# A change to a kernel

A Trainium2 kernel in raw Bass. Each change is traced through the code before it is run; then its result is given, and at the end why.

## The inputs

From the reference program:

~~~python
D_MODEL = 2048
BATCH = 1
SEQ = 512
DEPTH = 1
CHUNK = 64
Q_BLOCK = 128
EPS = 1e-6
ATT_HEADS = 8
ATT_KV_HEADS = 2
HEAD_DIM = 128
ATT_WIDTH = ATT_HEADS * HEAD_DIM
KV_WIDTH = ATT_KV_HEADS * HEAD_DIM
IDX_HEADS = 16
IDX_DIM = 64
INDEX_TOPK = 256
ROPE_THETA = 500000.0
ROPE_FRACTION = 4
SSM_GROUP_CH = 16
SSM_GROUPS = 32
SSM_WIDTH = SSM_GROUPS * SSM_GROUP_CH
SSM_STATE = 64
DT_MIN = 0.001
DT_MAX = 0.1
N_BRANCH = 2
SPLITS = (ATT_WIDTH, KV_WIDTH, KV_WIDTH, ATT_WIDTH,
          IDX_HEADS * IDX_DIM, IDX_DIM, IDX_HEADS,
          SSM_WIDTH, SSM_WIDTH,
          N_BRANCH * D_MODEL)
IN_WIDTH = sum(SPLITS)
kernel_name = "hybrid_dsa_s5_gated_merge"
_drawn_inputs = setup_inputs
def setup_inputs(seed: int = 0) -> dict:
    key = jax.random.key(seed)
    ks = jax.random.split(key, 20)
    f32 = jnp.float32
    def nrm(k, shape, scale):
        return jax.random.normal(k, shape, f32) * scale
    x = jax.random.normal(ks[0], (BATCH, SEQ, D_MODEL), f32)
    offset = jax.random.randint(ks[1], (BATCH, 1), 0, 4096, dtype=jnp.int32)
    positions = offset + jnp.arange(SEQ, dtype=jnp.int32)[None, :]
    g_norm = 1.0 + nrm(ks[2], (DEPTH, D_MODEL), 0.01)
    w_in = nrm(ks[3], (DEPTH, D_MODEL, IN_WIDTH), D_MODEL ** -0.5)
    b_merge = nrm(ks[4], (DEPTH, N_BRANCH * D_MODEL), 0.01)
    a_re = -0.5 + nrm(ks[5], (DEPTH, SSM_GROUPS, SSM_STATE), 0.01)
    a_im = (math.pi * jnp.arange(SSM_STATE, dtype=f32))[None, None, :] + nrm(ks[6], (DEPTH, SSM_GROUPS, SSM_STATE), 0.01)
    log_dt = jax.random.uniform(ks[7], (DEPTH, SSM_GROUPS), f32, math.log(DT_MIN), math.log(DT_MAX))
    ssm_b_re = nrm(ks[8], (DEPTH, SSM_GROUPS, SSM_STATE, SSM_GROUP_CH), (2 * SSM_GROUP_CH) ** -0.5)
    ssm_b_im = nrm(ks[9], (DEPTH, SSM_GROUPS, SSM_STATE, SSM_GROUP_CH), (2 * SSM_GROUP_CH) ** -0.5)
    ssm_c_re = nrm(ks[10], (DEPTH, SSM_GROUPS, SSM_GROUP_CH, SSM_STATE), SSM_STATE ** -0.5)
    ssm_c_im = nrm(ks[11], (DEPTH, SSM_GROUPS, SSM_GROUP_CH, SSM_STATE), SSM_STATE ** -0.5)
    ssm_d = nrm(ks[12], (DEPTH, SSM_GROUPS, SSM_GROUP_CH), 1.0)
    w_glu = nrm(ks[13], (DEPTH, SSM_WIDTH, SSM_WIDTH), SSM_WIDTH ** -0.5)
    b_glu = nrm(ks[14], (DEPTH, SSM_WIDTH), 0.01)
    w_att_out = nrm(ks[15], (DEPTH, ATT_WIDTH, D_MODEL), ATT_WIDTH ** -0.5)
    w_ssm_out = nrm(ks[16], (DEPTH, SSM_WIDTH, D_MODEL), SSM_WIDTH ** -0.5)
    w_out = nrm(ks[17], (DEPTH, D_MODEL, D_MODEL), D_MODEL ** -0.5)
    g_final = 1.0 + nrm(ks[18], (D_MODEL,), 0.01)
    return {"x": x, "positions": positions, "g_norm": g_norm, "w_in": w_in, "b_merge": b_merge,
            "a_re": a_re, "a_im": a_im, "log_dt": log_dt, "ssm_b_re": ssm_b_re, "ssm_b_im": ssm_b_im,
            "ssm_c_re": ssm_c_re, "ssm_c_im": ssm_c_im, "ssm_d": ssm_d, "w_glu": w_glu, "b_glu": b_glu,
            "w_att_out": w_att_out, "w_ssm_out": w_ssm_out, "w_out": w_out, "g_final": g_final}
def setup_inputs(seed=0):
    import zlib
    import numpy as np
    out = dict(_drawn_inputs(seed))
    spreads = {}
    factors = {'g_norm': 8.0,
     'b_merge': 42.529,
     'a_re': 64.0,
     'a_im': 48.168,
     'log_dt': 49.48,
     'ssm_b_re': 64.0,
     'ssm_b_im': 64.0,
     'ssm_c_re': 64.0,
     'ssm_c_im': 64.0,
     'b_glu': 64.0,
     'g_final': 32.297}
    for name, (base, spread) in spreads.items():
        noise = np.random.default_rng([zlib.crc32(name.encode()), seed]).standard_normal(out[name].shape)
        drawn = base * np.exp(spread * noise) if base else spread * noise
        out[name] = __import__('jax').numpy.asarray(drawn.astype(out[name].dtype))
    for name, factor in factors.items():
        out[name] = (out[name] * factor).astype(out[name].dtype)
    return out
~~~

## The kernel

This version passes the check below. Parts that the changes do not touch are left out, as marked.

~~~python
from contextlib import ExitStack
import concourse.bass as bass
import numpy as np
from concourse import mybir
F32 = mybir.dt.float32
F32R = mybir.dt.float32r
I32 = mybir.dt.int32
ALU = mybir.AluOpType
ACT = mybir.ActivationFunctionType
AX_X = mybir.AxisListType.X
P = 128
SEQ = 512
D = 2048
TOK = SEQ // P
KD = D // P
# ... lines 16 to 18 left out
IDX_HEADS, IDX_DIM, TOPK, CHUNK = 16, 64, 128, 64
THETA = 500000.0
GROUPS, GCH, STATE = 32, 16, 64
SSM_W = GROUPS * GCH
PAIRS = GROUPS // 2
QUADS = PAIRS // 4
WIDTHS = (ATT_W, KV_W, KV_W, ATT_W, IDX_HEADS * IDX_DIM, IDX_DIM, IDX_HEADS, SSM_W, SSM_W, 2 * D)
COL_Q, COL_K, COL_V, COL_AG, COL_QI, COL_KI, COL_WI, COL_U, COL_SG, COL_MERGE = (
# ... lines 27 to 32 stand in the diff
ROUND = 1.5 * 2.0 ** 23
# ... lines 34 to 36 left out
SEGMENTS = [("kidx", 1, 1), ("qidx", 8, 1), ("k", 2, 1), ("v", 2, 1), ("q", 8, 1), ("attgate", 8, 1), ("u", 4, 1),
            ("attout", 8, 2), ("merge0", 16, 1), ("ssmgate", 4, 1), ("glu", 1, 4), ("merge1_first", 2, 1),
            ("ssmout", 4, 4), ("merge1", 14, 1), ("out", 16, 1)]
EARLY = 2
PER_UNIT = {name: k for name, _, k in SEGMENTS}
UNIT0, TILE0 = {}, {}
_u = _t = 0
for _name, _n, _k in SEGMENTS:
    UNIT0[_name], TILE0[_name] = _u, _t
    _u, _t = _u + _n, _t + _n * _k
ITEMS_PER_UNIT = 4
ATT_STEPS = {("attgate", 6): range(0, 5), ("attgate", 7): range(5, 10),
# ... lines 49 to 51 left out
    for _ in range(3):
# ... lines 53 to 60 left out
    half = HD // 8
# ... lines 62 to 64 left out
    half = IDX_DIM // 8
# ... lines 66 to 71 left out
    parity = (row[:, None] // GCH) % 2 == (row[None, :] // STATE)
    return {"c_cols": freq, "c_ident": np.eye(P, dtype=np.float32), "c_parity": parity.astype(np.float32)}
def hybrid_kernel(nc, x, positions, g_norm, w_in, b_merge, a_re, a_im, log_dt, b_re, b_im, c_re, c_im, d_skip,
                  w_glu, b_glu, w_att_out, w_ssm_out, w_out, g_final, c_cols, c_ident, c_parity, out):
    w_in_v = w_in[0].rearrange("(k p) n -> p k n", p=P)
    w_att_v = w_att_out[0].rearrange("(k p) n -> p k n", p=P)
    w_ssm_v = w_ssm_out[0].rearrange("(k p) n -> p k n", p=P)
    w_glu_v = w_glu[0].rearrange("(k p) n -> p k n", p=P)
    w_out_v = w_out[0].rearrange("(k p) n -> p k n", p=P)
    x_v = x[0].rearrange("(t p) d -> t p d", p=P)
    out_v = out[0].rearrange("(t p) d -> t p d", p=P)
    with ExitStack() as ctx:
        base = -(-nc.sbuf_base // 32) * 32
        cursor = [base]
        def region(size):
            at = cursor[0]
            cursor[0] += size
            return at
        def at(name, offset, shape, dt=F32):
            return nc.alloc_sbuf_tensor_at(name, [P] + shape, dt, offset=offset)
# ... lines 92 to 100 stand in the diff
        g_cols = at("g_cols", region(160), [40])
        small = at("small", region(KB), [256])
        par = at("par", region(18 * 64), [18, PAIRS])
# ... lines 104 to 106 left out
        def take(name, shape, dt=F32):
            size = int(np.prod(shape)) * 4
            here = o[0]
# ... lines 110 to 127 left out
        ya = at("ya", r1, [KD, SEQ])
# ... lines 129 to 145 left out
        parity = take("parity", [P])
# ... lines 147 to 178 left out
        gate = at("gate", r4, [2, SEQ])
# ... lines 180 to 183 left out
        banks = [ctx.enter_context(nc.psum_tensor(f"bank{i}", [P, 512], F32)) for i in range(8)]
# ... lines 185 to 193 stand in the diff
        rstd_ready = sem("rstd_ready")
        rms_done, h_turned, h_high, h_low = (sem(n) for n in ("rms_done", "h_turned", "h_high", "h_low"))
        h_ready = sem("h_ready")
        v_step, a_step = sem("v_step"), sem("a_step")
        ang_ready, table_done = sem("ang_ready"), sem("table_done")
        kidx_ready = sem("kidx_ready")
# ... lines 200 to 209 left out
        gate_ready, gate_used = sem("gate_ready"), sem("gate_used")
        s_ready, g_ready, m_high, m_low = sem("s_ready"), sem("g_ready"), sem("m_high"), sem("m_low")
# ... lines 212 to 218 left out
        def tiles_through(u):
            for name, n, k in reversed(SEGMENTS):
                if u >= UNIT0[name]:
                    return TILE0[name] + (u - UNIT0[name] + 1) * k
            return 0
        def q_parts(h):
            i = h // 2
# ... lines 226 to 252 stand in the diff
            for t in range(1, TOK):
                sp.dma_start(xt[:, t, :], x_v[t]).then_inc(x_loaded[t], 16)
            n0 = IDX_DIM + IDX_HEADS
            sp.dma_start(w_raw[:, 0, 0:KD * n0].rearrange("p (k n) -> p k n", k=KD),
# ... lines 257 to 293 stand in the diff
                        sp.dma_start(res[:, t, :], x_v[t]).then_inc(res_loaded, 16)
                    sp.wait_ge(m_low, KD)
                    sp.dma_start(g_last[:, :], g_final.rearrange("(a d) -> a d", a=1).to_broadcast([P, D])
                                 ).then_inc(gf_loaded, 16)
            for t in range(TOK):
                sp.wait_ge(final_done, t + 1)
                sp.dma_start(out_v[t][:, 0:V_COLS], res[:, t, 0:V_COLS]).then_inc(stored, 16)
                sp.wait_ge(final_rest_done, t + 1)
                sp.dma_start(out_v[t][:, V_COLS:D], res[:, t, V_COLS:D]).then_inc(stored, 16)
            sp.wait_ge(stored, 2 * 16 * TOK)
        @block.gpsimd
        def _(pool):
            pool.wait_ge(g_loaded, 16)
# ... lines 307 to 343 stand in the diff
                if t:
                    pool.wait_ge(final_rest_done, t)
                pool.tensor_tensor(rest[:, :], res[:, t, V_COLS:D], g_last[:, V_COLS:D], ALU.mult).then_inc(rest_ready, 1)
        @block.tensor
        def _(pe):
# ... lines 349 to 365 left out
            h_hi = [act_hi[:, k, :] for k in range(KD)]
            h_lo = [act_lo[:, k, :] for k in range(KD)]
# ... lines 368 to 379 stand in the diff
                        out_ap = stream_bank[parity][:, 0:x_hi[0].shape[-1]]
                        product(out_ap, terms, x_hi, x_lo, between).then_inc(tile_done, 1)
                return body
# ... lines 383 to 395 left out
            pe.wait_ge(split_done, 1)
            width = IDX_DIM + IDX_HEADS
            product_high_first(stream_bank[0][0:width, :],
                               [(w_hi[:, 0, k * width:(k + 1) * width], w_lo[:, 0, k * width:(k + 1) * width], k)
                                for k in range(KD)], h_hi, h_lo).then_inc(tile_done, 1)
# ... lines 401 to 417 stand in the diff
                if n == 0:
# ... lines 419 to 429 left out
            for name, count in (("k", 2), ("v", 2), ("q", 8)):
# ... lines 431 to 437 stand in the diff
                        pe.wait_ge(wv_ready, 1)
                        pe.wait_ge(tile_free, TILE0["v"] + KV_HEADS)
# ... lines 440 to 445 left out
            def attention_step(s):
# ... lines 447 to 465 left out
                if s >= 3:
# ... lines 467 to 471 left out
                    for k in range(b + 1):
                        last = nc.tensor.matmul(sum_bank[i % 2][:, 0:P], v_tok[:, k, (h // 4) * HD:(h // 4 + 1) * HD],
# ... lines 474 to 493 stand in the diff
                    nc.tensor.transpose(pair_bank[r][:, q * P:(q + 1) * P],
                                        b_blk[:, r, q, :, :, :].rearrange("p a b c -> p (a b c)"), ident[:, :])
# ... lines 496 to 502 stand in the diff
                if q >= 2 and jj == 0:
# ... lines 504 to 522 left out
            for n in range(PAIRS + QUADS):
                name, i = ("merge0", n) if n < PAIRS else ("ssmgate", n - PAIRS)
                if 1 <= n <= PAIRS:
# ... lines 526 to 540 stand in the diff
                    pe.wait_ge(split_done, u + 1)
# ... lines 542 to 544 left out
                    steps = [(k, t, n) for k in ks for t in (1, 2, 3, 0) for n in range(2)]
                    if c == 7:
                        steps = [(k, t, n) for t in range(TOK) for n in range(2) for k in ks]
                    for k, t, n in steps:
                        if half == 0 and (k, t, n) == (0, 0, 0):
                            pe.wait_ge(tile_free, TILE0["out"])
                        if half == 1 and k == 0:
                            pe.wait_ge(bank_taken, 2 * t + n + 1)
# ... lines 553 to 559 stand in the diff
                        last = nc.tensor.matmul(out_ap, ml, w_hi[:, slot, w], start=False, stop=(k == KD - 1))
                        if k == KD - 1 and (t, n) != (TOK - 1, 1):
                            last.then_inc(bank_done, 1)
                    last.then_inc(tile_done, 1)
        @block.scalar
        def _(act):
            count = [0]
            def link(ins):
# ... lines 568 to 573 stand in the diff
# ... lines 574 to 581 left out
            for t in range(TOK):
                if t + 1 < TOK:
                    rms_of(t + 1)
                for kq in range(4):
                    n = 4 * t + kq
# ... lines 587 to 592 stand in the diff
                                 ACT.Copy).then_inc(tile_free, 1)
            for w in range(2):
# ... lines 595 to 597 left out
# ... lines 598 to 603 stand in the diff
            for i in range(1, 8):
# ... lines 605 to 610 stand in the diff
                    act.dma_start(par[rows, 0, :], a_re[0].rearrange("(j g) p -> g p j", g=2)[g]).then_inc(par_loaded, 16)
                    act.dma_start(par[rows, 1, :], a_im[0].rearrange("(j g) p -> g p j", g=2)[g]).then_inc(par_loaded, 16)
                    act.dma_start(par[rows, 2, :], log_dt.rearrange("o (j g) -> g o j", g=2)[g].to_broadcast([STATE, PAIRS])
# ... lines 614 to 620 stand in the diff
                        act.wait_ge(acc_done, n - 1)
                    nc.scalar.activation(relu[:, n % 2, 0:(b + 1) * P], pair_bank[n % 2][:, 0:(b + 1) * P], ACT.Relu,
                                         scale=IDX_DIM ** -0.5).then_inc(relu_done, 1)
# ... lines 624 to 633 left out
            def attention_step(s):
# ... lines 635 to 641 left out
                if 2 <= s < len(items) + 2:
# ... lines 643 to 647 left out
# ... lines 648 to 657 stand in the diff
# ... lines 658 to 661 left out
# ... lines 662 to 673 stand in the diff
            for r, src in enumerate((b_re, b_im)):
# ... lines 675 to 681 left out
            act.dma_start(parity[:, :], c_parity).then_inc(bc_loaded, 16)
# ... lines 683 to 688 stand in the diff
                    nc.scalar.activation(c_w[:, 1, :, :].rearrange("p q n -> p (q n)"), turn_bank[1][:, :], ACT.Copy, scale=-1.0
# ... lines 690 to 701 left out
            act.wait_ge(tile_done, TILE0["merge0"])
            u_high_part(0)
# ... lines 704 to 709 stand in the diff
                    act.wait_ge(ssm_loaded, 3 * 16)
                act.wait_ge(tile_done, t + 1)
                nc.scalar.activation(gate[:, j % 2, :], stream_bank[t % 2][:, :], ACT.Sigmoid, bias=g_cols[:, j:j + 1]
                                     ).then_inc(tile_free, 1)
# ... lines 714 to 716 left out
                if j + 1 < PAIRS:
# ... lines 718 to 729 stand in the diff
            def merge1_gate(j):
                act.wait_ge(gate_used, KD + j - 1)
                t = merge1_tile(j)
                copy_tile(t, gate[:, j % 2, :], stream_bank[t % 2][:, :], ACT.Sigmoid, bias=g_cols[:, 16 + j:17 + j])
# ... lines 734 to 751 stand in the diff
                nc.scalar.activation(res[:, t, V_COLS:D], rest[:, :], ACT.Copy, scale=small[:, 188 + t:189 + t]
# ... lines 753 to 758 stand in the diff
                        col = 160 + 4 * t + 2 * half + c
                        lo = half * 1024 + c * 512
                        link(nc.scalar.activation(ya[:, 0, :], res[:, t, lo:lo + 512], ACT.Square, accum_out=small[:, col:col + 1]))
# ... lines 762 to 770 left out
        def _(dve):
            v = nc.vector
            count = [0]
            def link(ins):
# ... lines 775 to 780 stand in the diff
# ... lines 781 to 816 left out
# ... lines 817 to 824 stand in the diff
# ... lines 825 to 827 left out
# ... lines 828 to 833 stand in the diff
            dve.wait_ge(table_done, 2)
            link(rotate(k_raw[0:IDX_DIM, :], rot_idx, idx_partner, IDX_DIM))
# ... lines 836 to 840 left out
            for i in range(8):
# ... lines 842 to 847 stand in the diff
                    link(v.tensor_copy(q_parts(h)[high], raw[high]))
                    last = v.tensor_tensor(q_parts(h)[low], raw[high], q_parts(h)[high].bitcast(F32), ALU.subtract)
# ... lines 850 to 874 left out
            for b in range(1, TOK):
                for h in range(IDX_HEADS):
# ... lines 877 to 879 left out
# ... lines 880 to 885 stand in the diff
                            buf = kT[:, unit, :] if unit < 2 else qT[:, unit - 4, :]
                            rotate(buf, rot_head, head_partner).then_inc(qk_ready, 1)
                            dve.wait_ge(qk_ready, unit + 1 if unit < 2 else unit - 1)
# ... lines 889 to 896 stand in the diff
# ... lines 897 to 905 left out
# ... lines 906 to 911 stand in the diff
# ... lines 912 to 925 left out
            for (c_, s_), (c2, s2) in zip(rotors, rotors[1:]):
                tt(p_(T1), c_, c_, ALU.mult)
# ... lines 928 to 933 stand in the diff
# ... lines 934 to 949 left out
                if s >= 3:
# ... lines 951 to 953 left out
                    if b == 0:
# ... lines 955 to 963 stand in the diff
            t_b = b_blk[:, 0, :, :, 0:1, :].rearrange("p q a b c -> p (q a b) c")
            for r, op in ((0, ALU.subtract), (1, ALU.add)):
# ... lines 966 to 968 left out
            for r in range(2):
# ... lines 970 to 978 stand in the diff
# ... lines 979 to 1009 left out
# ... lines 1010 to 1015 stand in the diff
                                b_hi[:, r, :, :].rearrange("p q n -> p (q n)").bitcast(F32), ALU.subtract).then_inc(b_split, 1)
# ... lines 1017 to 1023 left out
            for j in range(PAIRS):
# ... lines 1025 to 1028 left out
                v.tensor_tensor(p0, br, er, ALU.mult)
# ... lines 1030 to 1035 stand in the diff
                    u_low_part((j + 1) // 4)
# ... lines 1037 to 1060 left out
                    e_double(j + 1, 8)
# ... lines 1062 to 1067 stand in the diff
                v.tensor_tensor(s_lo[:, k, :], uT[:, k, :], s_hi[:, k, :].bitcast(F32), ALU.subtract).then_inc(ready, 1)
# ... lines 1069 to 1080 stand in the diff
                dve.wait_ge(m_high, k + 1)
                v.tensor_tensor(m_lo[:, k, :], ya[:, k, :], m_hi[:, k, :].bitcast(F32), ALU.subtract).then_inc(m_low, 1)
            for j in range(KD):
                dve.wait_ge(tile_free, TILE0["ssmout"] + j + 1 if j < EARLY else merge1_tile(j) + 1)
                g_ = gate[:, j % 2, :]
                link(v.tensor_tensor(g_, g_, yb[:, j, :], ALU.mult))
# ... lines 1087 to 1092 stand in the diff
                dve.wait_ge(squares_done, t + 1)
                v.reciprocal(small[:, 188 + t:189 + t], small[:, 184 + t:185 + t]).then_inc(scale_ready, 1)
# ... lines 1095 to 1103 stand in the diff
                            dve.wait_ge(tile_done, TILE0["out"] + 8 * half + 8)
# ... lines 1105 to 1126 left out
~~~

## The check

Each version is built for the chip and then run in the instruction-level simulator with its race detector on. The run must end, and the outputs must be finite and agree with the reference within bounds. A version can fail by a data race, a semaphore race, a deadlock, NaN or inf, wrong values, a read of memory that it has not written, or a refusal by the build. The simulator fills memory that was never written with NaN and refuses most reads of bytes that still belong to an earlier tile. The race detector takes semaphore waits and drains, with what follows from them, as order. Queue order serves between TensorE's matmuls and transposes, except in the row-tile case below; on another engine it does not order a compute instruction's write after an earlier compute instruction's read, whatever the distance. It also counts as data races, when nothing orders them, two engines on one PSUM bank and 32-partition quadrant, reads included; two matmuls from different row tiles of one tiling mode into one bank and quadrant; and two Pool instructions in which different Q7 cores both read or both write the same 16 partitions, the cores being counted from each operand's start partition. A wait on an engine's compute instruction covers its earlier compute instructions. Most reads of SBUF or PSUM bytes last written under another tensor's name are refused, padding included.

## Change 1, to the kernel above

~~~diff
--- before.py
+++ after.py
@@ -27,6 +27,7 @@
     int(c) for c in np.cumsum((0,) + WIDTHS[:-1]))
 V_COLS = 1344
 UNIT = 2048
+SLOTS = 3
 REPLACED = -3.4e38
 MASKED = -3.0e38
 TOOK_BELOW = -3.2e38
@@ -92,9 +93,10 @@
         KB = 1024
         act_hi = at("act_hi", region(32 * KB), [KD, SEQ], F32R)
         act_lo = at("act_lo", region(32 * KB), [KD, SEQ], F32R)
-        w_raw = at("w_raw", region(16 * KB), [2, UNIT])
-        w_hi = at("w_hi", region(16 * KB), [2, UNIT], F32R)
-        w_lo = at("w_lo", region(16 * KB), [2, UNIT], F32R)
+        w_at = region(8 * KB * SLOTS)
+        w_raw = at("w_raw", w_at, [SLOTS, UNIT])
+        w_lo = at("w_lo", w_at, [SLOTS, UNIT], F32R)
+        w_hi = at("w_hi", region(8 * KB * SLOTS), [SLOTS, UNIT], F32R)
         uT = at("uT", region(8 * KB), [QUADS, SEQ])
         ident = at("ident", region(KB // 2), [P])
         cols = at("cols", region(32), [6])
@@ -185,9 +187,8 @@
         stream_bank, pair_bank, turn_bank, sum_bank = banks[0:2], banks[2:4], banks[4:6], banks[6:8]
         def sem(name):
             return ctx.enter_context(nc.semaphore(name))
-        raw_loaded = [sem("raw_loaded0"), sem("raw_loaded1")]
+        raw_loaded = [sem(f"raw_loaded{i}") for i in range(SLOTS)]
         high_done, split_done = sem("high_done"), sem("split_done")
-        slot_claimed = sem("slot_claimed")
         tile_done, tile_free = sem("tile_done"), sem("tile_free")
         x_loaded = [sem(f"x_loaded{t}") for t in range(TOK)]
         ident_loaded, consts_loaded, g_loaded, ssm_loaded = (sem(n) for n in ("ident_loaded", "consts_loaded", "g_loaded", "ssm_loaded"))
@@ -226,27 +227,20 @@
             return q_even[:, i, :] if h % 2 == 0 else q_odd_a[:, i, :] if i < 2 else q_odd_b[:, i - 2, :]
         def merge1_tile(j):
             return TILE0["merge1_first"] + j if j < EARLY else TILE0["merge1"] + j - EARLY
-        def unit_loop(eng, name, body):
+        def units(name):
             n = dict((s, c) for s, c, _ in SEGMENTS)[name]
-            u0 = UNIT0[name]
-            if n < 4:
-                for i in range(n):
-                    body(u0 + i, (u0 + i) % 2, i)
-                return
-            with eng.Fori(0, n // 2) as i:
-                for half in range(2):
-                    body(u0 + half + 2 * i, (u0 + half) % 2, 2 * i + half)
+            return range(UNIT0[name], UNIT0[name] + n)
+        LAST_UNIT = UNIT0["out"] + 16
         @block.sync
         def _(sp):
             def raw(slot, k):
                 return w_raw[:, slot, :].rearrange("p (k n) -> p k n", k=k)
-            def loads(name, source, k):
-                def body(u, slot, i):
-                    sp.wait_ge(split_done, u - 1)
-                    sp.dma_start(raw(slot, k), source(i)).then_inc(raw_loaded[slot], 16)
-                unit_loop(sp, name, body)
+            def load(u, k, source):
+                if u >= SLOTS:
+                    sp.wait_ge(tile_done, tiles_through(u - SLOTS))
+                sp.dma_start(raw(u % SLOTS, k), source).then_inc(raw_loaded[u % SLOTS], 16)
             def w_in_cols(col):
-                return lambda i: w_in_v[:, :, bass.ds(col + P * i, P)]
+                return w_in_v[:, :, col:col + P]
             sp.dma_start(xt[:, 0, :], x_v[0]).then_inc(x_loaded[0], 16)
             sp.dma_start(ident[:, :], c_ident).then_inc(ident_loaded, 16)
             sp.dma_start(g_row[:, :], g_norm.to_broadcast([P, D])).then_inc(g_loaded, 16)
@@ -257,37 +251,30 @@
                          w_in_v[:, :, COL_KI:COL_KI + n0]).then_inc(raw_loaded[0], 16)
             for dst, src in ((cols[:, :], c_cols), (pos_i[:, :], positions.to_broadcast([P, SEQ]))):
                 sp.dma_start(dst, src).then_inc(consts_loaded, 16)
-            sp.dma_start(raw(1, KD), w_in_v[:, :, COL_QI:COL_QI + P]).then_inc(raw_loaded[1], 16)
-            sp.wait_ge(split_done, 1)
-            sp.dma_start(raw(0, KD), w_in_v[:, :, COL_QI + P:COL_QI + 2 * P]).then_inc(raw_loaded[0], 16)
-            with sp.Fori(1, 4) as i:
-                for half in range(2):
-                    sp.wait_ge(split_done, 2 * i + half)
-                    sp.dma_start(raw((1 + half) % 2, KD), w_in_v[:, :, bass.ds(2 * P * i + (COL_QI + half * P), P)]
-                                 ).then_inc(raw_loaded[(1 + half) % 2], 16)
+            for i, u in enumerate(units("qidx")):
+                load(u, KD, w_in_cols(COL_QI + P * i))
             with nc.allow_non_contiguous_dma(reason="one column per feature tile"):
                 sp.dma_start(g_cols[:, 0:32], b_merge[0].rearrange("(c p) -> p c", p=P)).then_inc(ssm_loaded, 16)
                 sp.dma_start(g_cols[:, 32:36], b_glu[0].rearrange("(c p) -> p c", p=P)).then_inc(ssm_loaded, 16)
                 sp.dma_start(g_cols[:, 36:40], d_skip[0].rearrange("(q g) c -> (g c) q", q=QUADS)).then_inc(ssm_loaded, 16)
-            loads("k", w_in_cols(COL_K), KD)
-            loads("v", w_in_cols(COL_V), KD)
-            loads("q", w_in_cols(COL_Q), KD)
-            loads("attgate", w_in_cols(COL_AG), KD)
-            loads("u", w_in_cols(COL_U), KD)
-            loads("attout", lambda i: w_att_v[:, :, bass.ds(2 * P * i, 2 * P)], 8)
-            loads("merge0", w_in_cols(COL_MERGE), KD)
-            loads("ssmgate", w_in_cols(COL_SG), KD)
-            loads("glu", lambda i: w_glu_v, 4)
-            loads("merge1_first", w_in_cols(COL_MERGE + D), KD)
-            loads("ssmout", lambda i: w_ssm_v[:, :, bass.ds(SSM_W * i, SSM_W)], 4)
-            loads("merge1", w_in_cols(COL_MERGE + D + EARLY * P), KD)
+            for name, col in (("k", COL_K), ("v", COL_V), ("q", COL_Q), ("attgate", COL_AG), ("u", COL_U)):
+                for i, u in enumerate(units(name)):
+                    load(u, KD, w_in_cols(col + P * i))
+            for i, u in enumerate(units("attout")):
+                load(u, 8, w_att_v[:, :, 2 * P * i:2 * P * (i + 1)])
+            for name, col in (("merge0", COL_MERGE), ("ssmgate", COL_SG)):
+                for i, u in enumerate(units(name)):
+                    load(u, KD, w_in_cols(col + P * i))
+            load(UNIT0["glu"], 4, w_glu_v)
+            for i, u in enumerate(units("merge1_first")):
+                load(u, KD, w_in_cols(COL_MERGE + D + P * i))
+            for i, u in enumerate(units("ssmout")):
+                load(u, 4, w_ssm_v[:, :, SSM_W * i:SSM_W * (i + 1)])
+            for i, u in enumerate(units("merge1")):
+                load(u, KD, w_in_cols(COL_MERGE + D + EARLY * P + P * i))
             for half in range(2):
-                with sp.Fori(0, 4) as i:
-                    for p in range(2):
-                        slot = (UNIT0["out"] + p) % 2
-                        sp.wait_ge(split_done, 2 * i + (UNIT0["out"] + 8 * half + p - 1))
-                        sp.dma_start(raw(slot, 2), w_out_v[:, bass.ds(4 * i + 2 * p, 2), half * 1024:half * 1024 + 1024]
-                                     ).then_inc(raw_loaded[slot], 16)
+                for c in range(8):
+                    load(UNIT0["out"] + 8 * half + c, 2, w_out_v[:, 2 * c:2 * c + 2, half * 1024:half * 1024 + 1024])
                 if half == 0:
                     sp.wait_ge(gate_used, 2 * KD)
                     for t in range(TOK):
@@ -307,37 +294,9 @@
             for i, t in enumerate((1, 2)):
                 pool.wait_ge(x_loaded[t], 16)
                 pool.tensor_tensor(xg[:, i, :], xt[:, t, :], g_row[:, :], ALU.mult).then_inc(xg_ready, 1)
-            def split(slot, u, n_el=UNIT):
-                pool.tensor_scalar(w_hi[:, slot, 0:n_el], w_raw[:, slot, 0:n_el], 1.0, 1.0, ALU.mult, ALU.mult
-                                   ).then_inc(high_done, 1)
-                pool.wait_ge(high_done, u + 1)
-                pool.tensor_tensor(w_lo[:, slot, 0:n_el], w_raw[:, slot, 0:n_el], w_hi[:, slot, 0:n_el].bitcast(F32),
-                                   ALU.subtract).then_inc(split_done, 1)
-            def gate_y_a(j, slot):
-                pool.wait_ge(tile_free, j + (TILE0["merge0"] + 1))
-                if not isinstance(j, int):
-                    pool.sem_inc(slot_claimed, 1)
-                here = ya[:, bass.ds(j, 1), :].rearrange("p a n -> p (a n)")
-                pool.tensor_tensor(here, here, gate[:, slot, :], ALU.mult).then_inc(gate_used, 1)
-            for name, n, k in SEGMENTS:
-                u0 = UNIT0[name]
-                for u in range(u0, u0 + (n if n < 4 else 2)):
-                    pool.wait_ge(raw_loaded[u % 2], 16 * (u // 2 + 1))
-                    if u >= 2:
-                        pool.wait_ge(tile_done, tiles_through(u - 2))
-                    split(u % 2, u, KD * (IDX_DIM + IDX_HEADS) if name == "kidx" else UNIT)
-                    if name == "ssmgate":
-                        gate_y_a(KD - 2 + u - u0, (u - u0) % 2)
-                if n >= 4:
-                    with pool.Fori(1, n // 2) as i:
-                        for half in range(2):
-                            slot = (u0 + half) % 2
-                            pool.wait_ge(raw_loaded[slot], 16 * i + 16 * ((u0 + half) // 2 + 1))
-                            pool.wait_ge(tile_done, 2 * k * i + (TILE0[name] + (half - 1) * k))
-                            pool.sem_inc(slot_claimed, 1)
-                            split(slot, 2 * i + (u0 + half))
-                            if name == "merge0":
-                                gate_y_a(2 * i + (half - 2), half)
+            for j in range(KD):
+                pool.wait_ge(tile_free, TILE0["merge0"] + j + 1)
+                pool.tensor_tensor(ya[:, j, :], ya[:, j, :], gate[:, j % 2, :], ALU.mult).then_inc(gate_used, 1)
             pool.wait_ge(gf_loaded, 16)
             for t in range(TOK):
                 pool.wait_ge(bank_taken, 8 + 2 * t + 2)
@@ -368,12 +327,13 @@
             def project(name, x_hi, x_lo, k_n):
                 per = dict((s, c) for s, _, c in SEGMENTS)[name]
                 n_el = per * P
-                def body(u, slot, i, between=None):
+                def body(u, i, between=None):
+                    slot = u % SLOTS
                     pe.wait_ge(split_done, u + 1)
                     for m in range(per):
                         t = (i * per) + (TILE0[name] + m)
-                        parity = (TILE0[name] + (per * ((slot - UNIT0[name]) % 2)) + m) % 2
-                        if not (isinstance(t, int) and t < 2):
+                        parity = t % 2
+                        if t >= 2:
                             pe.wait_ge(tile_free, t - 1)
                         terms = [(w_hi[:, slot, k * n_el + m * P:k * n_el + (m + 1) * P],
                                   w_lo[:, slot, k * n_el + m * P:k * n_el + (m + 1) * P], k) for k in range(k_n)]
@@ -401,17 +361,15 @@
             late_hi = [act_hi[:, k, P:SEQ] for k in range(KD)]
             late_lo = [act_lo[:, k, P:SEQ] for k in range(KD)]
             qi = project("qidx", late_hi, late_lo, KD)
-            qi(1, 1, 0)
+            qi(1, 0)
             pe.wait_ge(tile_free, 1)
             for t in range(TOK):
                 last = nc.tensor.transpose(turn_bank[0][:, IDX_HEADS * t:IDX_HEADS * (t + 1)],
                                            w_idxT[IDX_DIM:IDX_DIM + IDX_HEADS, t * P:(t + 1) * P],
                                            ident[IDX_DIM:IDX_DIM + IDX_HEADS, IDX_DIM:IDX_DIM + IDX_HEADS])
             last.then_inc(wv_turned, 1)
-            qi(2, 0, 1)
-            with pe.Fori(1, 4) as i:
-                qi(2 * i + 1, 1, 2 * i)
-                qi(2 * i + 2, 0, 2 * i + 1)
+            for i in range(1, 8):
+                qi(1 + i, i)
             idx_items = [(b, h) for b in range(1, TOK) for h in range(IDX_HEADS)]
             def indexer_item(n):
                 b, h = idx_items[n]
@@ -431,7 +389,7 @@
                 unit = project(name, h_hi, h_lo, KD)
                 for i in range(count):
                     first = ITEMS_PER_UNIT * done
-                    unit(UNIT0[name] + i, (UNIT0[name] + i) % 2, i,
+                    unit(UNIT0[name] + i, i,
                          lambda k: indexer_item(first + k // 4) if k % 4 == 2 else None)
                     done += 1
                     if (name, i) == ("q", 0):
@@ -474,20 +432,18 @@
                                                 pT[:, i % 2, k * P:(k + 1) * P], start=(k == 0), stop=(k == b))
                     last.then_inc(pv_done, 1)
             attgate = project("attgate", h_hi, h_lo, KD)
-            with pe.Fori(0, 3) as i:
-                for half in range(2):
-                    attgate(2 * i + (UNIT0["attgate"] + half), (UNIT0["attgate"] + half) % 2, 2 * i + half)
+            for i in range(6):
+                attgate(UNIT0["attgate"] + i, i)
             for name, i in (("attgate", 6), ("attgate", 7), ("u", 0), ("u", 1), ("u", 2), ("u", 3)):
                 steps = ATT_STEPS.get((name, i), range(0))
                 behind = {(KD - 1) * (n + 1) // len(steps) - 1: s for n, s in enumerate(steps)}
-                project(name, h_hi, h_lo, KD)(UNIT0[name] + i, (UNIT0[name] + i) % 2, i,
+                project(name, h_hi, h_lo, KD)(UNIT0[name] + i, i,
                                               lambda k: attention_step(behind[k]) if k in behind else None)
             pe.wait_ge(a_low, HEADS)
             attout = project("attout", [a_hi[:, k, :] for k in range(8)], [a_lo[:, k, :] for k in range(8)], 8)
             u0 = UNIT0["attout"]
-            with pe.Fori(0, 3) as i:
-                for half in range(2):
-                    attout(2 * i + (u0 + half), (u0 + half) % 2, 2 * i + half)
+            for i in range(6):
+                attout(u0 + i, i)
             pe.wait_ge(ssm_w_ready, 1)
             for r in range(2):
                 for q in range(QUADS):
@@ -496,7 +452,7 @@
                     last = nc.tensor.transpose(turn_bank[r][:, q * P:(q + 1) * P], c_nat[:, r, q, :], ident[:, :])
             last.then_inc(ssm_w_turned, 1)
             for i in (6, 7):
-                attout(u0 + i, (u0 + i) % 2, i)
+                attout(u0 + i, i)
             def y_of(j):
                 q, jj = j // 4, j % 4
                 pe.wait_ge(x_ready, j + 1)
@@ -526,15 +482,17 @@
                     bu_of(n - 1)
                 if n == 2:
                     pe.wait_ge(c_w_done, 1)
-                project(name, h_hi, h_lo, KD)(UNIT0[name] + i, (UNIT0[name] + i) % 2, i,
+                project(name, h_hi, h_lo, KD)(UNIT0[name] + i, i,
                                               lambda k: y_of(n - 2) if k == KD // 2 and 2 <= n <= PAIRS + 1 else None)
             sh, sl = [s_hi[:, k, :] for k in range(4)], [s_lo[:, k, :] for k in range(4)]
             pe.wait_ge(s_ready, 4)
-            unit_loop(pe, "glu", project("glu", sh, sl, 4))
-            unit_loop(pe, "merge1_first", project("merge1_first", h_hi, h_lo, KD))
-            pe.wait_ge(g_ready, 4)
-            unit_loop(pe, "ssmout", project("ssmout", sh, sl, 4))
-            unit_loop(pe, "merge1", project("merge1", h_hi, h_lo, KD))
+            for name, hi, lo, k_n in (("glu", sh, sl, 4), ("merge1_first", h_hi, h_lo, KD), ("ssmout", sh, sl, 4),
+                                      ("merge1", h_hi, h_lo, KD)):
+                if name == "ssmout":
+                    pe.wait_ge(g_ready, 4)
+                unit = project(name, hi, lo, k_n)
+                for i, u in enumerate(units(name)):
+                    unit(u, i)
             for half in range(2):
                 for c in range(8):
                     u = UNIT0["out"] + 8 * half + c
@@ -553,7 +511,7 @@
                         out_ap = banks[2 * t + n][:, :]
                         m_hi, m_lo = (s_hi, s_lo) if k < QUADS else (act_hi, act_lo)
                         mh, ml = m_hi[:, k, t * P:(t + 1) * P], m_lo[:, k, t * P:(t + 1) * P]
-                        slot = u % 2
+                        slot = u % SLOTS
                         w = slice(k % 2 * 1024 + n * 512, k % 2 * 1024 + n * 512 + 512)
                         nc.tensor.matmul(out_ap, mh, w_hi[:, slot, w], start=(k == 0), stop=False)
                         nc.tensor.matmul(out_ap, mh, w_lo[:, slot, w], start=False, stop=False)
@@ -568,6 +526,13 @@
                 count[0] += 1
                 ins.then_inc(a_step, 1)
                 act.wait_ge(a_step, count[0])
+            highs = [0]
+            def high_through(u_last):
+                for u in range(highs[0], min(u_last + 1, LAST_UNIT)):
+                    n_el = KD * (IDX_DIM + IDX_HEADS) if u == 0 else UNIT
+                    act.wait_ge(raw_loaded[u % SLOTS], 16 * (u // SLOTS + 1))
+                    nc.scalar.activation(w_hi[:, u % SLOTS, 0:n_el], w_raw[:, u % SLOTS, 0:n_el], ACT.Copy).then_inc(high_done, 1)
+                highs[0] = max(highs[0], u_last + 1)
             def copy_tile(t, dst, src, func=ACT.Copy, **kw):
                 act.wait_ge(tile_done, t + 1)
                 nc.scalar.activation(dst, src, func, **kw).then_inc(tile_free, 1)
@@ -587,6 +552,8 @@
                     act.wait_ge(h_turned, n + 1)
                     nc.scalar.activation(act_hi[:, 4 * kq:4 * kq + 4, t * P:(t + 1) * P],
                                          banks[n % 8][:, :].rearrange("p (k n) -> p k n", k=4), ACT.Copy).then_inc(h_high, 1)
+                if t >= 1:
+                    high_through(t - 1)
             act.wait_ge(tile_done, 1)
             nc.scalar.activation(k_raw[0:IDX_DIM, :], stream_bank[0][0:IDX_DIM, :], ACT.Copy).then_inc(kidx_raw, 1)
             nc.scalar.activation(w_idxT[IDX_DIM:IDX_DIM + IDX_HEADS, :], stream_bank[0][IDX_DIM:IDX_DIM + IDX_HEADS, :],
@@ -598,6 +565,7 @@
                 nc.scalar.activation(table[:, 0, :], ang[:, 1, :], ACT.Sin, scale=-1.0, bias=small[:, 251:252]).then_inc(table_done, 1)
             act.wait_ge(table_done, 4)
             copy_tile(1, q_raw[:, 0, 0:SEQ - P], stream_bank[1][:, 0:SEQ - P])
+            high_through(3)
             act.wait_ge(wv_turned, 1)
             nc.scalar.activation(w_idx[:, :, :].rearrange("p t h -> p (t h)"), turn_bank[0][:, 0:TOK * IDX_HEADS], ACT.Copy,
                                  scale=IDX_HEADS ** -0.5).then_inc(wv_ready, 1)
@@ -605,6 +573,7 @@
                 if i >= 2:
                     act.wait_ge(qidx_ready, i - 1)
                 copy_tile(1 + i, q_raw[:, i % 2, 0:SEQ - P], stream_bank[(1 + i) % 2][:, 0:SEQ - P])
+                high_through(3 + i)
             with nc.allow_non_contiguous_dma(reason="one column per pair of groups"):
                 for g in range(2):
                     rows = slice(STATE * g, STATE * g + STATE)
@@ -614,7 +583,9 @@
                                   ).then_inc(par_loaded, 16)
             n = 0
             for dst in [kT[:, i, :] for i in range(2)] + [vT[:, i, :] for i in range(2)] + [qT[:, i, :] for i in range(8)]:
-                for _ in range(ITEMS_PER_UNIT):
+                for item in range(ITEMS_PER_UNIT):
+                    if item == 3:
+                        high_through(UNIT0["k"] + n // ITEMS_PER_UNIT + 2)
                     b = 1 + n // IDX_HEADS
                     act.wait_ge(logit_done, n + 1)
                     if n >= 2:
@@ -648,10 +619,14 @@
                     nc.scalar.activation(pT[:, i % 2, 0:(b + 1) * P], turn_bank[i % 2][:, 0:(b + 1) * P], ACT.Copy
                                          ).then_inc(pT_ready, 1)
             for i in range(HEADS):
-                for s in ATT_STEPS.get(("attgate", i), ()):
+                steps = ATT_STEPS.get(("attgate", i), ())
+                for s in steps:
                     attention_step(s)
+                    if s == steps[3 * len(steps) // 4]:
+                        high_through(UNIT0["attgate"] + i + 2)
                 t = TILE0["attgate"] + i
                 copy_tile(t, gate_a[:, i, :], stream_bank[t % 2][:, :], ACT.Silu)
+                high_through(UNIT0["attgate"] + i + 2)
                 if i == 2:
                     act.wait_ge(par_loaded, 6 * 16)
                     nc.scalar.activation(par[:, 3, :], par[:, 2, :], ACT.Exp).then_inc(par_done, 1)
@@ -662,12 +637,16 @@
                     nc.scalar.activation(par[:, 11, :], par[:, 10, :], ACT.Sin, scale=-1.0, bias=small[:, 251:252]
                                          ).then_inc(par_done, 1)
             for i in range(QUADS):
-                for s in ATT_STEPS.get(("u", i), ()):
+                steps = ATT_STEPS.get(("u", i), ())
+                for s in steps:
                     attention_step(s)
+                    if s == steps[3 * len(steps) // 4]:
+                        high_through(UNIT0["u"] + i + 2)
                 if i == QUADS - 1:
                     for h in range(HEADS):
                         act.wait_ge(att_ready, 24 + h + 1)
                         nc.scalar.activation(a_hi[:, h, :], gate_a[:, h, :], ACT.Copy).then_inc(a_high, 1)
+                    high_through(UNIT0["u"] + i + 2)
                 t = TILE0["u"] + i
                 copy_tile(t, uT[:, i, :], stream_bank[t % 2][:, :])
             act.wait_ge(a_low, HEADS)
@@ -683,6 +662,8 @@
             for i in range(16):
                 t = TILE0["attout"] + i
                 copy_tile(t, ya[:, i, :], stream_bank[t % 2][:, :])
+                if i % 2 == 0:
+                    high_through(UNIT0["attout"] + i // 2 + 2)
                 if i == 11:
                     act.wait_ge(ssm_w_turned, 1)
                     nc.scalar.activation(c_w[:, 0, :, :].rearrange("p q n -> p (q n)"), turn_bank[0][:, :], ACT.Copy)
@@ -704,6 +685,7 @@
             e_scale(0)
             for j in range(KD):
                 t = TILE0["merge0"] + j
+                high_through(UNIT0["merge0"] + j + 2)
                 if j >= 2:
                     act.wait_ge(gate_used, j - 1)
                 if j == 0:
@@ -718,12 +700,14 @@
                     e_scale(j + 1)
                 if j >= 6 and (j - 6) % 4 == 0:
                     gelu((j - 6) // 4)
+            high_through(UNIT0["ssmgate"] + 2)
             act.wait_ge(x_ready, PAIRS)
             for i in range(QUADS):
                 t = TILE0["ssmgate"] + i
                 copy_tile(t, gate_s[:, i, :], stream_bank[t % 2][:, :], ACT.Silu)
                 if i == 1:
                     gelu(QUADS - 1)
+                high_through(UNIT0["ssmgate"] + i + 2)
             for i in range(4):
                 t = TILE0["glu"] + i
                 copy_tile(t, gate_glu[:, i, :], stream_bank[t % 2][:, :], ACT.Sigmoid, bias=g_cols[:, 32 + i:33 + i])
@@ -734,18 +718,24 @@
             def high_of_merge(k):
                 act.wait_ge(gate_used, KD + k + 1)
                 nc.scalar.activation((s_hi if k < QUADS else act_hi)[:, k, :], ya[:, k, :], ACT.Copy).then_inc(m_high, 1)
+            high_through(UNIT0["glu"] + 2)
             for j in range(EARLY):
                 merge1_gate(j)
+                high_through(UNIT0["merge1_first"] + j + 2)
             for i in range(KD):
                 t = TILE0["ssmout"] + i
                 copy_tile(t, yb[:, i, :], stream_bank[t % 2][:, :])
+                if i % 4 == 2:
+                    high_through(UNIT0["ssmout"] + i // 4 + 2)
             for j in range(EARLY, KD):
                 merge1_gate(j)
+                high_through(UNIT0["merge1"] + j - EARLY + 2)
                 if 8 <= j < 8 + QUADS:
                     high_of_merge(j - 8)
             act.wait_ge(tile_done, TILE0["out"])
             for k in range(QUADS, KD):
                 high_of_merge(k)
+            high_through(UNIT0["out"] + 9)
             def scale_rest(t):
                 act.wait_ge(rest_ready, t + 1)
                 act.wait_ge(scale_ready, t + 1)
@@ -753,6 +743,7 @@
                                      ).then_inc(final_rest_done, 1)
             n = 0
             for half in range(2):
+                high_through(LAST_UNIT - 1 if half == 1 else UNIT0["out"] + 9)
                 for t in range(TOK):
                     for c in range(2):
                         act.wait_ge(bank_taken, n + 1)
@@ -775,6 +766,14 @@
                 count[0] += 1
                 ins.then_inc(v_step, 1)
                 dve.wait_ge(v_step, count[0])
+            lows = [0]
+            def low_through(u_last):
+                for u in range(lows[0], min(u_last + 1, LAST_UNIT)):
+                    n_el = KD * (IDX_DIM + IDX_HEADS) if u == 0 else UNIT
+                    dve.wait_ge(high_done, u + 1)
+                    v.tensor_tensor(w_lo[:, u % SLOTS, 0:n_el], w_raw[:, u % SLOTS, 0:n_el],
+                                    w_hi[:, u % SLOTS, 0:n_el].bitcast(F32), ALU.subtract).then_inc(split_done, 1)
+                lows[0] = max(lows[0], u_last + 1)
             def rounded(out_ap, in_ap, factor):
                 link(v.tensor_scalar(out_ap, in_ap, factor, ROUND, ALU.mult, ALU.add))
                 link(v.tensor_scalar(out_ap, out_ap, ROUND, None, ALU.subtract))
@@ -817,8 +816,10 @@
             low_of_h(1)
             norm(2)
             norm(3)
+            low_through(0)
             low_of_h(2)
             low_of_h(3)
+            low_through(1)
             dve.wait_ge(consts_loaded, 32)
             link(v.tensor_copy(pos_f[:, :], pos_i[:, :]))
             for w in range(2):
@@ -828,6 +829,8 @@
                 reduce_angle(ang[:, 0, :], tmp[:, :])
                 v.scalar_tensor_tensor(ang[:, 1, :], ang[:, 0, :], -1.0, ang[:, 0, :], ALU.mult, ALU.max).then_inc(ang_ready, 1)
                 dve.wait_ge(ang_ready, w + 1)
+                if w == 0:
+                    low_through(2)
             idx_partner = [q + 8 if q < 8 else q - 8 if q < 16 else q for q in range(32)]
             head_partner = [(q + 16) % 32 for q in range(32)]
             dve.wait_ge(kidx_raw, 1)
@@ -842,6 +845,7 @@
                 dve.wait_ge(tile_free, TILE0["qidx"] + i + 1)
                 raw = q_raw[:, i % 2, 0:SEQ - P]
                 link(rotate(raw, rot_idx, idx_partner, P, P))
+                low_through(UNIT0["qidx"] + i + 2)
                 for h in (2 * i, 2 * i + 1):
                     high = slice(IDX_DIM * (h % 2), IDX_DIM * (h % 2) + IDX_DIM)
                     low = slice(IDX_DIM - high.start, P - high.start)
@@ -880,6 +884,7 @@
                     n += 1
                     if n % ITEMS_PER_UNIT == 0:
                         unit = n // ITEMS_PER_UNIT - 1
+                        low_through(UNIT0["k"] + unit + 2)
                         t = TILE0["k"] + unit
                         if unit < 2 or unit >= 4:
                             dve.wait_ge(tile_free, t + 1)
@@ -889,8 +894,10 @@
                 if b > 1:
                     close_topk(b - 1)
                 open_topk(b)
-            for _ in range(TOPK // 8):
+            for n in range(TOPK // 8):
                 topk_round(TOK - 1)
+                if n in (4, 11):
+                    low_through(UNIT0["attgate"] + 2 + n // 8)
             close_topk(TOK - 1)
             link(v.memset(bias0[:, :], 0.0))
             link(v.memset(bias0[0:CHUNK, CHUNK:P], MASKED))
@@ -906,6 +913,7 @@
             tt(p_(TH), p_(AI), p_(DT), ALU.mult)
             reduce_angle(p_(TH), p_(KT))
             v.scalar_tensor_tensor(p_(ATH), p_(TH), -1.0, p_(TH), ALU.mult, ALU.max).then_inc(par_go, 1)
+            low_through(UNIT0["attgate"] + 4)
             dve.wait_ge(par_done, 4)
             tt(p_(LBR), p_(MAG), p_(COS), ALU.mult)
             tt(p_(LBI), p_(MAG), p_(SIN), ALU.mult)
@@ -928,6 +936,8 @@
                 tt(p_(T2), s_, s_, ALU.mult)
                 tt(c2, p_(T1), p_(T2), ALU.subtract)
                 link(v.scalar_tensor_tensor(s2, c_, 2.0, s_, ALU.mult, ALU.mult))
+            low_through(UNIT0["attgate"] + 6)
+            low_after = {1: 28, 4: 29, 9: 30, 17: 31, 25: 32, 34: 33}
             items = [(b, h) for b in range(TOK) for h in range(HEADS)]
             for s in range(len(items) + 3):
                 if s < len(items):
@@ -955,9 +965,12 @@
                         dve.wait_ge(tile_free, TILE0["attgate"] + h + 1)
                     ga = gate_a[:, h, b * P:(b + 1) * P]
                     v.tensor_tensor(ga, sum_bank[i % 2][:, 0:P], ga, ALU.mult).then_inc(att_ready, 1)
+                if s in low_after:
+                    low_through(low_after[s])
             for h in range(HEADS):
                 dve.wait_ge(a_high, h + 1)
                 v.tensor_tensor(a_lo[:, h, :], gate_a[:, h, :], a_hi[:, h, :].bitcast(F32), ALU.subtract).then_inc(a_low, 1)
+            low_through(UNIT0["u"] + 5)
             def spread(col, n_):
                 return col.unsqueeze(2).to_broadcast([P, PAIRS, n_])
             dve.wait_ge(bc_loaded, 9 * 16)
@@ -970,9 +983,11 @@
                 for g in range(2):
                     dst = b_blk[:, r, :, :, g:g + 1, :].rearrange("p q a b c -> p (q a b) c")
                     link(v.tensor_scalar(dst, b_bar[:, r, :, :], cols[:, 4 + g:5 + g], None, ALU.mult))
+            low_through(UNIT0["attout"] + 2)
             par_b = parity[:, :].unsqueeze(1).to_broadcast([P, QUADS, P])
             link(v.tensor_tensor(c_nat[:, 0, :, :], c_nat[:, 0, :, :], par_b, ALU.mult))
             v.tensor_tensor(c_nat[:, 1, :, :], c_nat[:, 1, :, :], par_b, ALU.mult).then_inc(ssm_w_ready, 1)
+            low_through(UNIT0["attout"] + 7)
             dve.wait_ge(ssm_w_turned, 1)
             for r in range(2):
                 link(v.tensor_copy(b_hi[:, r, :, :].rearrange("p q n -> p (q n)"), pair_bank[r][:, :]))
@@ -1010,6 +1025,7 @@
             def u_low_part(q):
                 dve.wait_ge(u_high, q + 1)
                 v.tensor_tensor(u_lo[:, :], uT[:, q, :], u_hi[:, :].bitcast(F32), ALU.subtract).then_inc(u_low, 1)
+            low_through(UNIT0["merge0"] + 1)
             dve.wait_ge(tile_done, TILE0["merge0"])
             for r in range(2):
                 v.tensor_tensor(b_lo[r][:, :, :].rearrange("p q n -> p (q n)"), pair_bank[r][:, :],
@@ -1030,6 +1046,7 @@
                 v.tensor_tensor(p1, bi, ei, ALU.mult)
                 v.tensor_tensor(p2, bi, er, ALU.mult)
                 v.tensor_tensor(p3, br, ei, ALU.mult).then_inc(bu_used, 1)
+                low_through(UNIT0["merge0"] + j + 2)
                 if nxt:
                     e_start(j + 1)
                 if nxt and j % 4 == 3:
@@ -1062,6 +1079,7 @@
                 if j >= 5 and j % 4 == 1:
                     y_of_quad(j // 4 - 1)
                 dve.wait_ge(x_ready, j + 1)
+            low_through(UNIT0["ssmgate"] + 2)
             y_of_quad(QUADS - 1)
             def split_s(k, ready):
                 link(v.tensor_copy(s_hi[:, k, :], uT[:, k, :]))
@@ -1069,12 +1087,17 @@
             for k in range(QUADS):
                 dve.wait_ge(gelu_done, k + 1)
                 split_s(k, s_ready)
+            low_through(UNIT0["ssmgate"] + 3)
             for n_, seg, gate_ in ((0, "ssmgate", gate_s), (1, "glu", gate_glu)):
                 for k in range(QUADS):
                     dve.wait_ge(tile_free, TILE0[seg] + k + 1)
                     link(v.tensor_tensor(uT[:, k, :], uT[:, k, :], gate_[:, k, :], ALU.mult))
+                    if seg == "ssmgate" and k >= 2:
+                        low_through(UNIT0["glu"] + k - 2)
+            low_through(UNIT0["merge1_first"] + 1)
             for k in range(QUADS):
                 split_s(k, g_ready)
+            low_through(UNIT0["ssmout"] + 1)
             dve.wait_ge(gate_used, KD)
             def low_of_merge(k):
                 m_hi, m_lo = (s_hi, s_lo) if k < QUADS else (act_hi, act_lo)
@@ -1087,6 +1110,7 @@
                 v.tensor_tensor(ya[:, j, :], ya[:, j, :], g_, ALU.add).then_inc(gate_used, 1)
                 if 9 <= j < 9 + QUADS:
                     low_of_merge(j - 9)
+                low_through(UNIT0["merge1"] + 1 if j == EARLY - 1 else UNIT0["merge1"] + j - EARLY + 2 if j >= EARLY else 0)
             for k in range(QUADS, KD):
                 low_of_merge(k)
             def finish(t):
@@ -1095,9 +1119,11 @@
                 dve.wait_ge(scale_ready, t + 1)
                 v.scalar_tensor_tensor(res[:, t, 0:V_COLS], res[:, t, 0:V_COLS], small[:, 188 + t:189 + t], g_last[:, 0:V_COLS],
                                        ALU.mult, ALU.mult).then_inc(final_done, 1)
+            low_through(UNIT0["out"] + 7)
             dve.wait_ge(res_loaded, 16 * TOK)
             dve.wait_ge(gf_loaded, 16)
             for half in range(2):
+                low_through(LAST_UNIT - 1 if half == 1 else UNIT0["out"] + 9)
                 for t in range(TOK):
                     for n in range(2):
                         if (t, n) == (TOK - 1, 1):
~~~

### Trace

1. Hunks, in order.
- Constants: `SLOTS = 3`.
- SBUF: `w_raw` and `w_lo` now share `w_at` (3 slots of 8 KB); `w_hi` gets its own 3 slots.
- Semaphores: three `raw_loaded`; `slot_claimed` goes.
- SP: `unit_loop` and `Fori` become Python loops; `load` waits on `tile_done` instead of `split_done`.
- Pool: splitting goes; only `gate_y_a` and the final `rest` work stay.
- PE: `slot = u % SLOTS`, parity `t % 2`, loops unrolled.
- ACT: `high_through` writes `w_hi` and increments `high_done`, placed through the program.
- DVE: `low_through` writes `w_lo` over `w_raw` and increments `split_done`, placed through the program.

2. Space. Before: 3 x 16 KB = 48 KB. After: 24 + 24 = 48 KB. No later region moves. Semaphores: one added, one removed. Closed.

3. Aliasing: can a read meet bytes last written under the other name? Per slot: the DMA writes `w_raw`, ACT reads `w_raw`, DVE reads `w_raw` and writes `w_lo` at the same addresses elementwise, PE reads `w_lo`, and the next DMA writes `w_raw`. Unit 0 covers `KD * 80` = 1280 elements, and `n_el` is 1280 for `u == 0` on both engines. Unit 3 then rewrites all 2048. Every later unit fills 2048: 16x128, 8x256, 4x512, 2x1024. The in-place subtract is one fp32 two-source op; by the Trainium skill's VectorE page `tensor_tensor` has no mode that splits a tensor into two halves, so the exact overlap is safe. Closed.

4. Slot reuse. `load(u)` waits `tile_done >= tiles_through(u - 3)`. For u=3 this is 1; u=35 waits for unit 32, value 33; u=97 waits for unit 94, value 118. That increment sits on the last matmul of the unit, which follows PE's `split_done` wait, which follows DVE's `high_done` wait, which follows ACT's `raw_loaded` wait. All readers of slot u-3 are therefore ordered before the DMA. ACT's write of `w_hi` waits `raw_loaded[u % 3] >= 16 * (u // 3 + 1)`, so it follows the same chain. One DMA at most is in flight per semaphore. No race.

5. Operands. ACT Copy into F32R is the form already used for `act_hi`; DVE subtract into F32R is the form of `a_lo`. All SBUF, partition 0. PE parity `t % 2` matches ACT's `stream_bank[t % 2]`.

6. Deadlock is the real question: three engines now exchange units in program order. Unit bases: qidx 1, k 9, v 11, q 13, attgate 21, u 29, attout 33, merge0 41, ssmgate 57, glu 61, merge1_first 62, ssmout 64, merge1 68, out 82.

7. Start. ACT does highs 0, 1, 2 in the rms loop, with no slot wait. DVE does lows 0, 1, 2 before the second angle. `high_through(3)` needs `tile_done` 1, already seen. In qidx, ACT at i does high 3+i, whose load needs unit i, already copied; DVE at i does low 3+i. PE's unit 3+i follows. At i=7: high 10, low 10.

8. Indexer. ACT does high 11+d before item 3 of block d; its load needs unit 8+d, already copied. DVE does low 11+d after that item. PE reaches unit 11+d after units 9+d and 10+d, and unit 9+d issued those four items. Last: d=11, unit 22. Closed.

9. attgate. DVE does low 23 at round 4 and low 24 at round 11. ACT's high 23 follows the copy of tile 21 (low 21 done), and high 24 follows tile 22. At i=2 ACT copies tile 23, does high 25 and signals the first `par_done`. DVE raises `par_go`, does low 25, and then waits `par_done` 4. Could ACT sit before those signals needing unit 26? The line choosing their i is the printed `if i == 2:`. At i=3 only units up to 24 are needed, which DVE has split; at i=4 tile 25 would need low 25, which comes after DVE's wait for the first `par_done`; at i=5 tile 26 would need low 26, which comes later in `low_through(UNIT0["attgate"] + 6)`. The printed lines settle this: the signals stand at i=2.

10. Attention. Low 27 precedes the loop. `low_after` gives 28 at s=1 (high 28 at ACT i=5) and 29 at s=4 (ACT does high 29 after step 3; its load needs unit 26). At i=7, steps 5 to 9, high 30 follows step 8 and DVE takes it at s=9; its load needs unit 27. PE carries steps 5 to 9 inside unit 28, whose low came at s=1. The u split of the remaining steps is left out, but 17:31, 25:32, 34:33 trail highs placed three quarters through each u block. Low 34 follows `a_lo`; ACT's high 34 precedes its `a_low` wait and needs only unit 31.

11. attout. ACT at even i does high 35+i/2 after tile 33+i; at i=0 the load needs unit 32. DVE's low 35 precedes `ssm_w_ready`, then lows 36 to 40 run as highs come. PE does units 33 to 38 before waiting `ssm_w_ready`, which DVE has already raised. ACT's `ssm_w_turned` wait at i=11 comes after high 40. Highs 41 and 42 at i=12 and 14 serve DVE's `low_through(42)`. Closed.

12. merge0. ACT j starts with high 43+j, needing unit 40+j. That unit holds `y_of(j-3)`, so it needs DVE's trip j-3, whose `e_scale` was issued by ACT trip j-3. DVE j does low 43+j, needing only the start of ACT trip j. PE unit 41+n needs low 41+n from DVE trip n-2, whose `bu_of(n-2)` was issued before unit 40+n. The gelu at ACT trip 6 needs DVE trip 5, which needs no later ACT trip. At j=15: unit 58; ACT's high 59 precedes `x_ready` 16.

13. Pool now waits `tile_free >= 49 + j + 1`, after ACT wrote both `ya` (attout) and gate j; ACT's `gate_used` waits protect the two gate slots. Pool's final `rest` keeps its `bank_taken` wait. Closed.

14. ssmgate to merge1. Highs 60, 61, 62 follow ACT copies i=1, 2, 3; DVE's low 60 comes before it needs tile 68, and lows 61 and 62 come at k=2, 3. High 63 follows the glu copies, with low 61 done. Highs 66 to 69 follow ssmout copies 2, 6, 10, 14; DVE takes all four at j=1, after its `gate_used` increment, so PE units 66 to 69 get fed in turn. For j >= 2 ACT does high 68+j after gate j, DVE low 68+j after it, while gate j+1 needs unit 67+j only, low at DVE j-1.

15. out. ACT finishes `high_of_merge` before highs up to 91, DVE finishes `low_of_merge` before low 89. Load 89 needs unit 86, split in sequence. SP then loads `res` and `g_last` (`m_low` 16 already due) and units 90, 91, needing units 87, 88. DVE then takes banks; the second half's lows 92 to 97 follow. Load 95 needs unit 92, which needs eight `bank_taken`, given in the first half. ACT's first-half squares end on those same eight. No cycle.

16. Weighing. Data order, aliasing, space and operands close. The riskiest new access is the DMA into `w_raw` over `w_lo`; `sp.wait_ge(tile_done, tiles_through(u - SLOTS))` closes it. Every handshake traced is acyclic. The forecast is a pass.

Verdict before the run: it passes the check (chance of passing: 82 in 100).

### Result

The version passed the check. It also gave the right result on a Trainium2 chip.

## Why change 1 passed

A near version deadlocked:

~~~text
DeadlockException: Deadlock detected!
simulate(): machine quiescent with 12 timeline(s) still parked — deadlock:
  Core 0: SP waits for PE, PE waits for DVE, DVE waits for SP.
  Core 0: SP is stuck at I-306 (DMACopy, kernel.py:241): tile_done (Sem105) is 107 and must be >= 108. PE I-5456 (Matmult, kernel.py:518) would add 1, but comes 48 instructions after I-5408, where PE is stuck; 13 more instructions would add to it.
  Core 0: PE is stuck at I-5408 (EventSemaphore, just before kernel.py:516): split_done (Sem104) is 84 and must be >= 85. DVE I-9437 (TensorTensor, kernel.py:774) would add 1, but comes 1 instruction after I-9436, where DVE is stuck; 13 more instructions would add to it.
[cut]
~~~

From that version to this one:

~~~diff
--- before.py
+++ after.py
@@ -1120,4 +1120,5 @@
                 v.scalar_tensor_tensor(res[:, t, 0:V_COLS], res[:, t, 0:V_COLS], small[:, 188 + t:189 + t], g_last[:, 0:V_COLS],
                                        ALU.mult, ALU.mult).then_inc(final_done, 1)
+            low_through(UNIT0["out"] + 7)
             dve.wait_ge(res_loaded, 16 * TOK)
             dve.wait_ge(gf_loaded, 16)
~~~

The easiest place to break is the end, where SP and DVE each wait on the other's later work. SP issues the loads of units 82 to 89 before the `res` loads, and `load` waits on `tile_done` for the unit three back. DVE's last low in the merge loop is `low_through(UNIT0["merge1"] + j - EARLY + 2)`, 83 at j = 15. It then reaches `dve.wait_ge(res_loaded, 16 * TOK)`.

The line `low_through(UNIT0["out"] + 7)` before that wait splits units 84 to 89. PE can then run unit 86, which gives `tile_done` 110 and lets SP issue load 89 and then the `res` loads.

The near version lacks only that line. In its message `split_done` is 84, so lows 0 to 83 ran, and PE waits for 85, unit 84. `tile_done` is 107, units 82 and 83 finished; SP needs 108, the wait of load 87. DVE stands one instruction before the next subtract and waits for SP, likely on `res_loaded`; its own entry is cut. No `res` load comes until load 89 has been issued. The rule comes from the code: a DVE wait on work queued behind a load must follow DVE's splits that free that load's slot.

The trace in hindsight. Step 15 decided it: low 89 is split before DVE takes banks, and load 89 needs unit 86. It did not name the `res_loaded` wait that makes this placement necessary, and step 16 named the DMA over `w_lo` as the riskiest access instead.

Step 1 is false in "only `gate_y_a` and the final `rest` work stay": Pool also keeps the `xg` products, `pool.tensor_tensor(xg[:, i, :], xt[:, t, :], g_row[:, :], ALU.mult)`.

Step 10 left the remaining `u` steps open, on a left-out line. The pass settles that they do not deadlock in this version.

To carry over. When one engine's splitting work is moved into another engine's program order, check each wait on a load that is queued behind weight loads: the splits that free those loads' slots must be issued before that wait.
